# A change to a kernel

A Trainium2 kernel in raw Bass. Each change is traced through the code before it is run; then its result is given, and at the end why.

## The inputs

From the reference program:

~~~python
D_MODEL = 1024
BATCH = 1
SEQ = 512
DEPTH = 2
N_MIXERS = 2
HEAD_DIM = 64
A_Q_HEADS = 12
A_KV_HEADS = 4
A_GROUP = A_Q_HEADS // A_KV_HEADS
WINDOW = 128
BLOCK = 128
SPAN = BLOCK + 2 * WINDOW
B_HEADS = 12
GRID_W = 64
NB_ROWS_MAX = 8
NB_COLS = 16
MEM_HEADS = 4
MEM_LEN = 256
N_BUCKETS = 32
MAX_DISTANCE = 128
D_FF = -(-8 * D_MODEL // (3 * 256)) * 256
RMS_EPS = 1e-6
A_IN = (A_Q_HEADS + 2 * A_KV_HEADS + MEM_HEADS) * HEAD_DIM
B_IN = (3 * B_HEADS + MEM_HEADS) * HEAD_DIM
MIX_WIDTH = (A_Q_HEADS + MEM_HEADS) * HEAD_DIM
NEG = -1e30
DEPTH_2 = 1
CHUNK = 64
RWKV_HEAD_DIM = 64
RWKV_WIDTH = D_MODEL
RWKV_HEADS = RWKV_WIDTH // RWKV_HEAD_DIM
CONV_WIDTH = D_MODEL
CONV_KERNEL = 31
DECAY_LORA = D_MODEL // 16
A_LORA = D_MODEL // 16
V_LORA = D_MODEL // 32
G_LORA = D_MODEL // 8
D_FF_2 = -(-8 * D_MODEL // (3 * 256)) * 256
N_IN_COLS = 3 * RWKV_WIDTH + 2 * CONV_WIDTH + 2 * D_MODEL
LN_EPS = 1e-5
GN_EPS = 64e-5
_drawn_inputs = setup_inputs
def setup_inputs(seed=0):
    out = dict(first_inputs(seed))
    for name, value in second_inputs(seed + 1).items():
        if name != "x":
            out[name + "_2"] = value
    return out
def setup_inputs(seed=0):
    import zlib
    import numpy as np
    out = dict(_drawn_inputs(seed))
    spreads = {}
    factors = {'sink_a': 8.0,
     'post_ffn_norm_2': 3.04,
     'decay_w1_2': 3.373,
     'decay_w2_2': 3.676,
     'gn_w_2': 4.063,
     'gn_b_2': 48.262,
     'conv_b_2': 8.0,
     'conv_ln_b_2': 36.916,
     'conv_ln_w_2': 5.798}
    for name, (base, spread) in spreads.items():
        noise = np.random.default_rng([zlib.crc32(name.encode()), seed]).standard_normal(out[name].shape)
        drawn = base * np.exp(spread * noise) if base else spread * noise
        out[name] = __import__('jax').numpy.asarray(drawn.astype(out[name].dtype))
    for name, factor in factors.items():
        out[name] = (out[name] * factor).astype(out[name].dtype)
    return out
~~~

## The kernel

This version passes the check below. Parts that the changes do not touch are left out, as marked.

~~~python
import numpy as np
import concourse.bass as bass
from concourse import mybir
from contextlib import ExitStack
P = 128
D = 1024
KD = D // P
TOK = 512
NT = TOK // P
HD = 64
HEADS = 12
MEM = 256
# ... lines 13 to 15 left out
RH = D // HD
C = 64
NC = TOK // C
# ... lines 19 to 38 left out
    half = np.arange(P) // HD
# ... lines 40 to 42 left out
    half, exact = 16, 8
# ... lines 44 to 78 left out
M_STRICT, M_INCL, M_UP, M_LOW, M_EYE = 0, 1, 2, 3, 9
class Panel:
    def __init__(self, src, kc, scale=None, split=False):
        self.src, self.kc, self.scale, self.split = src, kc, scale, split
# ... lines 83 to 86 left out
def build(nc, t, out, scratch):
# ... lines 88 to 91 left out
    with ctx:
# ... lines 93 to 96 left out
        sg = Signals()
        base = 16512
        cursor = [base]
        def at(name, shape, offset, dt=f32):
            return nc.alloc_sbuf_tensor_at(name, shape, dt, offset=offset)
        def take(name, shape, dt=f32):
# ... lines 103 to 106 left out
        ident = take("ident", [P, P])
        head_ones = take("head_ones", [P, P])
        masks = take("masks", [P, 10, C])
# ... lines 110 to 120 left out
        decay_end = take("decay_end", [P, KD, NC])
# ... lines 122 to 129 left out
        x_off = cursor[0]
# ... lines 131 to 136 left out
        h_off = cursor[0]
# ... lines 138 to 141 left out
        big = cursor[0]
        unit = 16384
# ... lines 144 to 158 left out
        tok_out = at("tok_out", [P, 2, 8, HD], so + 6208 + 4608)
        rpb_raw = at("rpb_raw", [P, HEADS, 8, 32], so)
        mix_out = at("mix_out", [P, KD, TOK], big)
        mix_sq = at("mix_sq", [P, KD, TOK], big + unit)
        pre_sq = at("pre_sq", [P, KD, TOK], big + 2 * unit)
# ... lines 164 to 168 left out
        x_in = at("x_in", [P, NT, D], big)
        mem_in = at("mem_in", [P, 2, D], big + unit)
        vec_rows = at("vec_rows", [P, 4, P], big + unit + 8192)
        memT = at("memT", [P, KD, MEM], big + 2 * unit)
        mem_sq = at("mem_sq", [P, KD, MEM], big + 2 * unit + 8192)
        mem_t = at("mem_t", [P, KD, MEM], big + 3 * unit)
        u_r, u_k, u_v, u_w, u_kk, u_b = (at(f"u_{n}", [P, KD, TOK], big + i * unit)
# ... lines 176 to 192 stand in the diff
        g2 = at("g2", [P, D], o_mem)
        gate_t = [u_b[:, i, :] for i in range(2)]
        z_t = [z_stage[:, i, :] for i in range(2)]
        lora_t = [u_b[:, 4 + i, :] for i in range(2)]
        end = max(ro, ffo + 8192, so + 12288 + 3072 + 2048)
        assert end <= nc.sbuf_usable_end, (end, nc.sbuf_usable_end)
        ps = ctx.enter_context(nc.psum_tensor("ps", [P, 8, 512], f32))
# ... lines 200 to 206 left out
        def linear(name, version, per_group=1):
            l = Linear(name, version, per_group)
            linears.append(l)
# ... lines 210 to 286 left out
        def units(layer):
            lst = []
            for tile in range(8):
                for e in range(2):
                    for blk in range(NT):
# ... lines 292 to 295 left out
                            u["from"] = (e, qmT[:, tile - 6, :])
# ... lines 297 to 300 left out
                        elif layer == 0:
                            head = 2 * tile + e
                            par, i = (head // 3) % 2, (head // 6) * 3 + head % 3
# ... lines 304 to 313 left out
                        else:
# ... lines 315 to 317 left out
                            u["from"] = (e, qT[:, tile, :])
# ... lines 319 to 325 left out
                            for w in (blk, blk + 1):
                                w0 = max(0, 128 * w - 64)
                                n = min(TOK, 128 * w + 64) - w0
                                u["v"].append((w0 - s0, n, vtok[0:n, w, vc:vc + HD]))
                        lst.append(u)
# ... lines 331 to 337 left out
        V_FIRST = {"mv0": 0, "mv1": 2, "v0": 4, "v1": 6, "end": 12}
        block = ctx.enter_context(nc.Block())
        loaded_at, count = [], [0] * 4
        for p, pan in enumerate(panels):
            count[p % 4] += 32 if pan.split else 16
            loaded_at.append(count[p % 4])
# ... lines 344 to 358 stand in the diff
        def parts(kind, half, i, bank):
# ... lines 360 to 374 stand in the diff
            eng.wait_ge(bank_out[2 * (m % 4) + half], m // 4 + 1)
        def product_out(eng, kind, i):
            half_out(eng, kind, i, 0)
            half_out(eng, kind, i, 1)
        vec_loads = []
        i = 0
        while i < len(VECS):
            name = VECS[i]
            cnt = VECS.count(name)
            if name == "r_k_2":
                rows = t[name][0].rearrange("(c e) n -> c (e n)", e=2)
            else:
                a = t[name] if len(t[name].shape) == 2 else t[name][0]
                rows = a.rearrange("v (c p) -> (v c) p", p=P)
# ... lines 389 to 406 left out
        def scale_by_decay(dve, c):
# ... lines 408 to 414 left out
            nc.vector.tensor_tensor(u_k[:, c, :], u_k[:, c, :], inv, ALU.mult).then_inc(sg["k_tilde"], 1)
        @block.sync
        def _(sp):
# ... lines 418 to 420 left out
            for p, pan in enumerate(panels):
# ... lines 422 to 457 left out
                dst = raw[:, p % 4, 0:pan.kc, :]
                if pan.split:
                    sp.dma_start(dst[:, :, 0:64], pan.src[0]).then_inc(loaded[p % 4], 16)
                    sp.dma_start(dst[:, :, 64:128], pan.src[1]).then_inc(loaded[p % 4], 16)
                else:
                    sp.dma_start(dst, pan.src).then_inc(loaded[p % 4], 16)
# ... lines 464 to 470 left out
        def _(pool):
# ... lines 472 to 493 left out
            def attention(layer):
# ... lines 495 to 502 left out
                def widen(tile):
                    for e in range(2):
                        b, src = ul[8 * tile + 4 * e]["from"]
                        ins = nc.gpsimd.tensor_scalar(q_wide[:, e, tile, :], src, head_ones[:, 64 * b:64 * b + 1], None, ALU.mult)
                    ins.then_inc(sg["q_wide_ready"], 1)
# ... lines 508 to 543 left out
            def b_of(c):
                pool.wait_ge(sg["rk_ready"], c + 1)
                nc.gpsimd.tensor_tensor(u_b[:, c, :], u_b[:, c, :], u_kk[:, c, :], ALU.mult).then_inc(sg["b_ready"], 1)
# ... lines 547 to 553 left out
            for i in range(3 * KD):
                split_lo(L["z"].p0 + i + 2)
                freed(pool, L["z"].g0 + i)
                dst = scratch["z"][i] if i < 2 * KD else scratch["conv"][i - 2 * KD]
                pool.dma_start(dst, z_t[i % 2]).then_inc(sg[f"z_out{i % 2}"], 16)
# ... lines 559 to 564 left out
                for c in EXP_SLOTS.get(i - 1, ()):
                    b_tilde_of(c)
            split_lo(L["rwkv_out"].p0 + 2)
            for par in range(2):
                pool.wait_ge(sg[f"bonus_out{par}"], 16 * KD // 2)
            pool.wait_ge(sg["w_sig"], KD)
# ... lines 571 to 592 stand in the diff
            for par in range(2):
                pool.wait_ge(sg[f"z_out{par}"], 16 * 3 * KD // 2)
            for c in range(KD):
                pool.dma_start(u_kk[:, c, :], scratch["z"][c]).then_inc(sg["merge_in"], 16)
                pool.dma_start(u_w[:, c, :], scratch["z"][KD + c]).then_inc(sg["merge_in"], 16)
                pool.dma_start(u_b[:, c, :], scratch["conv"][c]).then_inc(sg["merge_in"], 16)
            pool.dma_start(x_res[:, :, :], scratch["x"]).then_inc(sg["x_in_again"], 16)
            for c in range(KD):
                split_lo(L["rwkv_out"].p0 + c + 2)
                pool.wait_ge(sg["z_sig"], 2 * (c + 1))
                nc.gpsimd.tensor_tensor(u_b[:, c, :], u_b[:, c, :], u_w[:, c, :], ALU.mult).then_inc(sg["conv_gated"], 1)
# ... lines 604 to 606 left out
            add_residual("out2", u_r)
# ... lines 608 to 610 left out
        def _(act):
# ... lines 612 to 614 left out
            def link(ins):
                own[0] += 1
                ins.then_inc(sg["act_own"], 1)
                act.wait_ge(sg["act_own"], own[0])
            def split_hi(upto):
                while nxt[0] < min(upto, len(panels)):
# ... lines 621 to 628 left out
                    nc.scalar.activation(w_hi[p % 2][:, 0:pan.kc, :], raw[:, p % 4, 0:pan.kc, :],
                                         ACT.Copy).then_inc(hi_done, 1)
# ... lines 631 to 643 left out
            def squares(src, dst, ready, count, width=TOK):
                for c in range(KD):
                    act.wait_ge(ready, count + c + 1)
                    nc.scalar.activation(dst[:, c, 0:width], src[:, c, 0:width], ACT.Square).then_inc(sg["sq_ready"], 1)
# ... lines 648 to 670 left out
            def prenorm_late(version, x_count, gain, name):
                act.wait_ge(used, last_reader[version - 1])
                for c in range(KD):
                    act.wait_ge(sg["x_new"], x_count + c + 1)
                    nc.scalar.activation(h_hi[:, c, :], x_res[:, c, :], ACT.Copy, scale=gain(c)).then_inc(hh, 1)
# ... lines 676 to 678 left out
            def evac_squares(name, dst, sq, permuted=False):
                for i, b in groups(name):
# ... lines 681 to 685 left out
                    nc.scalar.activation(d, src, ACT.Copy).then_inc(bank_free[b], 1)
# ... lines 687 to 698 left out
            def attention(layer):
                b0 = NU * layer
                ul = U[layer]
                def out_of(i):
# ... lines 703 to 707 left out
                    rows = [m for _, m, _ in u["v"]]
# ... lines 709 to 741 left out
            def values(name, width=TOK):
                def turned(c):
                    act.wait_ge(sg["v_turned"], V_FIRST[name] + c + 1)
                    bank, c0 = 4 + 2 * (c % 2), c * P
# ... lines 746 to 749 left out
                    else:
                        dst = vtok[:, 0:NT, c0:c0 + P] if name == "v0" else mv[:, int(name[2]), :, c0:c0 + P]
# ... lines 752 to 805 left out
            for i, b in groups("lora"):
                if i % 2:
                    nc.scalar.activation(lora_t[0], ps[:, b, :], ACT.Copy).then_inc(bank_free[b], 1)
                    act.wait_ge(sg["lora_sum"], i // 2 + 1)
                    if i == 1:
                        nc.scalar.activation(lora_wa[0:64, :], lora_t[1][0:64, :], ACT.Tanh)
                        nc.scalar.activation(lora_wa[64:P, :], lora_t[1][64:P, :], ACT.Copy).then_inc(sg["lora_ready"], 1)
# ... lines 813 to 849 left out
            def decay_of(c):
# ... lines 851 to 857 left out
                nc.scalar.activation(decay_end[:, c, :], cum[:, :, C - 1], ACT.Exp, scale=-DECAY).then_inc(sg["decay"], 1)
            def staged(i, b):
                if i >= 2:
                    act.wait_ge(sg[f"z_out{i % 2}"], 16 * (i // 2))
                nc.scalar.activation(z_t[i % 2], ps[:, b, :], ACT.Copy).then_inc(bank_free[b], 1)
            def beside(i):
                if i == 2:
                    mean()
                if i == 5:
                    for c in range(KD):
                        act.wait_ge(sg["conv_centered"], c + 1)
                        nc.scalar.activation(u_w[:, c, :], u_kk[:, c, :], ACT.Square).then_inc(sg["conv_sq"], 1)
# ... lines 870 to 882 left out
                for c in W_SLOTS.get(i, ()):
                    w_of(c)
                for c in EXP_SLOTS.get(i, ()):
                    decay_of(c)
            act.wait_ge(sg["x_out"], 16)
            for i, b in groups("z"):
                staged(i, b)
                beside(i)
            act.wait_ge(used, last_reader[8])
            high(9, u_w)
            for i, b in groups("conv_out"):
                staged(2 * KD + i, b)
                beside(2 * KD + i)
# ... lines 896 to 914 stand in the diff
                    nc.scalar.activation(u_k[:, c, :], u_r[:, c, :], ACT.Square).then_inc(sg["y_sq"], 1)
                if c >= 2 and c < KD + 2:
                    act.wait_ge(sg["y_sq_sums"], c - 1)
                    if c >= 4:
                        act.wait_ge(sg["y_rec"], c - 3)
                    nc.scalar.activation(head_stat[:, c % 2, 0, 0:8], ps[:, (6, 2)[c % 2], 0:8], ACT.Sqrt,
                                         scale=1.0 / HD, bias=eps[:, 2:3]).then_inc(sg["y_std"], 1)
            act.wait_ge(sg["merge_in"], 16 * 3 * KD)
            for c in range(KD):
                act.wait_ge(sg["t_ready"], n["t"] + c + 1)
                nc.scalar.activation(h_hi[:, c, :], u_r[:, c, :], ACT.Copy).then_inc(hh, 1)
                for gate in (u_kk, u_w):
# ... lines 927 to 936 left out
            for i in range(NT):
                act.wait_ge(sg["out_t"], i + 1)
                nc.scalar.activation(out_s[:, i, 0:512], ps[:, i, :], ACT.Copy).then_inc(sg["out_ready0"], 1)
        @block.vector
        def _(dve):
            n = {"rms": 0, "spread": 0, "hid": 0, "step": 0, "post": 0, "gate": 0, "pre": 0}
            own = [0]
            def link(ins):
                own[0] += 1
                ins.then_inc(sg["dve_own"], 1)
                dve.wait_ge(sg["dve_own"], own[0])
# ... lines 948 to 954 left out
            def sum_squares(sq):
                for c in range(KD - 1):
                    n["post"] += 1
                    dve.wait_ge(sg["post_sq"], n["post"])
                    if c:
                        dve.wait_ge(sg["sum_step"], n["step"])
                        nc.vector.tensor_tensor(sq[:, 0, :], sq[:, 0, :], sq[:, c, :], ALU.add).then_inc(sg["sum_step"], 1)
                        n["step"] += 1
                n["post"] += 1
            def low(version, src, gain=None, width=TOK):
                for c in range(KD):
                    dve.wait_ge(hh, KD * version + c + 1)
                    a, hi, lo = src[:, c, 0:width], h_hi[:, c, 0:width].bitcast(f32), h_lo[:, c, 0:width]
                    if gain:
                        nc.vector.scalar_tensor_tensor(lo, a, gain(c), hi, ALU.mult, ALU.subtract).then_inc(hl, 1)
                    else:
                        nc.vector.tensor_tensor(lo, a, hi, ALU.subtract).then_inc(hl, 1)
            def low_of_chunk(version, src, gain, c):
                dve.wait_ge(hh, KD * version + c + 1)
                nc.vector.scalar_tensor_tensor(h_lo[:, c, :], src[:, c, :], gain(c), h_hi[:, c, :].bitcast(f32),
                                               ALU.mult, ALU.subtract).then_inc(hl, 1)
            def sum_pre(c):
                n["pre"] += 1
                dve.wait_ge(sg["pre_sq"], n["pre"])
                if c:
# ... lines 980 to 982 left out
                    ins = nc.vector.tensor_tensor(o, pre_sq[:, c, :], a, ALU.add)
                    if c < KD - 1:
                        link(ins)
                    else:
                        ins.then_inc(sg["pre_sum"], 1)
            def residual(post, late=None):
# ... lines 989 to 993 left out
                for c in range(KD + 4):
                    if post and c < KD:
                        freed(dve, L[name].g0 + c)
                        nc.vector.scalar_tensor_tensor(src[:, c, :], src[:, c, :], gain(c), ps[:, 5, :],
                                                       ALU.mult, ALU.mult).then_inc(sg["post_scaled"], 1)
# ... lines 999 to 1086 left out
            for i, e in enumerate((EPS_RMS, EPS_LN, EPS_GN)):
                ins = nc.vector.memset(eps[:, i:i + 1], e)
# ... lines 1089 to 1172 left out
            for i in range(3 * KD):
# ... lines 1174 to 1177 left out
                nc.vector.scalar_tensor_tensor(u[:, c, 1:TOK], ps[:, g % 4, 0:TOK - 1], vec("mu_rkv_2", c, which),
                                               u[:, c, 1:TOK], ALU.mult, ALU.add).then_inc(bank_free[g % 4], 1)
                conv(6)
            conv(len(conv_steps))
            def add_up(src, ready):
                acc = ps[:, 6, :]
                for c in range(1, KD):
# ... lines 1185 to 1187 left out
                    ins = nc.vector.tensor_tensor(o, src[:, c, :], a, ALU.add)
                    if c < KD - 1:
                        link(ins)
                ins.then_inc(sg["conv_sum"], 1)
# ... lines 1192 to 1222 left out
            def bonus_of(c):
# ... lines 1224 to 1226 left out
                nc.vector.tensor_tensor(tmp_flat[4 + c % 2], u_v[:, c, :], ps[:, 7, :], ALU.mult).then_inc(sg["bonus_v"], 1)
# ... lines 1228 to 1240 left out
            for i in (0, 2):
                ins = nc.vector.memset(tmp[i][:, :, 0:1], 1.0)
            ins.then_inc(sg["temps_free"], 1)
            dve.wait_ge(sg["starts_loaded"], 16)
            for c in range(KD + 2):
                if c < KD:
                    dve.wait_ge(sg["w_sig"], c + 1)
                    nc.vector.tensor_tensor_scan(u_w[:, c, :], starts[:, :], u_w[:, c, :], 0.0, ALU.mult, ALU.add
                                                 ).then_inc(sg["cum_ready"], 1)
                if c >= 2:
                    scale_by_decay(dve, c - 2)
            for par in range(2):
# ... lines 1253 to 1302 stand in the diff
                    dve.wait_ge(sg["y_sums"], c + 1)
                    nc.vector.scalar_tensor_tensor(u_r[:, c, :], ps[:, 4 + c % 2, :], -1.0 / HD, u_r[:, c, :], ALU.mult,
                                                   ALU.add).then_inc(sg["y_centered"], 1)
                if 2 <= c < KD + 2:
                    k = c - 2
                    dve.wait_ge(sg["y_std"], k + 1)
# ... lines 1309 to 1311 left out
                if c >= 4:
                    k = c - 4
                    y = u_r[:, k, :]
                    dve.wait_ge(sg["y_spread"], k + 1)
                    nc.vector.scalar_tensor_tensor(y, y, vec("gn_w_2", k), ps[:, (3, 7)[k % 2], :], ALU.mult, ALU.mult
# ... lines 1317 to 1322 left out
                    nc.vector.tensor_tensor(y, y, ps[:, k % 2, :], ALU.mult).then_inc(sg["t_ready"], 1)
            low(10, u_r)
            for c in range(KD):
# ... lines 1326 to 1332 left out
                nc.vector.tensor_tensor(u_kk[:, c, :], u_kk[:, c, :], u_b[:, c, :], ALU.add).then_inc(sg["t_ready"], 1)
# ... lines 1334 to 1340 left out
        def _(pe):
            n = {"sum": 0, "hid": 0, "post": 0, "t": 0, "copies": 0, "sq": 0, "step": 0, "out": 0, "pre": 0}
            def chunk_sums(src, first, last, blocks=NT):
                for j in range(blocks):
                    ins = nc.tensor.matmul(ps[:, 4, j:j + 1], src[:, j * P:(j + 1) * P], ones_col[:, 0:1],
                                           start=(first and j == 0), stop=(last and j == blocks - 1))
                if last:
                    n["sum"] += 1
                    ins.then_inc(sg["sums_done"], 1)
# ... lines 1350 to 1380 left out
            def project(name, width=TOK, between=None):
                l = L[name]
                for i in range(l.groups):
# ... lines 1384 to 1386 left out
                    for q in range(l.per_group):
# ... lines 1388 to 1392 left out
                        for k in range(pan.kc):
# ... lines 1394 to 1404 left out
                            first, end = q == 0 and k == 0, q == l.per_group - 1 and k == pan.kc - 1
# ... lines 1406 to 1474 left out
            def values(name, width=TOK):
                l = L[name]
                def turn(c):
# ... lines 1478 to 1482 left out
                    bank = 4 + 2 * (c % 2)
# ... lines 1484 to 1596 left out
            def beside(i):
# ... lines 1598 to 1617 left out
                for c in W_SLOTS.get(i, ()):
                    pre_w(c)
            project("z", between={i: (lambda i=i: beside(i)) for i in range(2 * KD)})
            project("conv_out", between={i: (lambda i=i: beside(2 * KD + i)) for i in range(KD)})
            pe.wait_ge(*reader[0])
# ... lines 1623 to 1629 stand in the diff
                for half in range(2):
                    bank = banks[half]
                    if m >= 4:
# ... lines 1633 to 1720 stand in the diff
            pe.wait_ge(sg["g2_loaded"], 16)
            def gate(c):
                nc.tensor.matmul(ps[:, c % 2, :], g2[:, c * P:(c + 1) * P], lora_g[:, :], start=True, stop=True
                                 ).then_inc(sg["gate_done"], 1)
            for c in range(KD + 3):
                if c < KD:
                    if c >= 2:
                        pe.wait_ge(sg["y_centered"], c - 1)
                    nc.tensor.matmul(ps[:, 4 + c % 2, :], head_ones[:, :], u_r[:, c, :], start=True, stop=True
                                     ).then_inc(sg["y_sums"], 1)
                if 2 <= c < KD + 2:
# ... lines 1732 to 1735 left out
                    for j in range(NT):
                        last = nc.tensor.matmul(ps[:, (6, 2)[k % 2], 2 * j:2 * j + 2], u_k[:, k, j * P:(j + 1) * P], head_ones[:, 0:P:HD],
# ... lines 1738 to 1774 left out
def kernel(**inputs):
# ... lines 1776 to 1792 left out
    for name, shape in (("tvec", (HEADS, 16, 512)), ("rpb_rows", (16, 8 * (HEADS * 8 * 31 + 16) + 16)), ("x", (P, KD, TOK)), ("z", (2 * KD, P, TOK)),
                        ("conv", (KD, P, TOK)), ("bonus", (KD, P, TOK))):
        scratch[name] = nc.dram_tensor("scratch_" + name, shape, f32, kind="Internal").ap()
# ... lines 1796 to 1799 left out
~~~

## The check

Each version is built for the chip and then run in the instruction-level simulator with its race detector on. The run must end, and the outputs must be finite and agree with the reference within bounds. A version can fail by a data race, a semaphore race, a deadlock, NaN or inf, wrong values, a read of memory that it has not written, or a refusal by the build. The simulator fills memory that was never written with NaN and refuses most reads of bytes that still belong to an earlier tile. The race detector takes semaphore waits and drains, with what follows from them, as order. Queue order serves between TensorE's matmuls and transposes, except in the row-tile case below; on another engine it does not order a compute instruction's write after an earlier compute instruction's read, whatever the distance. It also counts as data races, when nothing orders them, two engines on one PSUM bank and 32-partition quadrant, reads included; two matmuls from different row tiles of one tiling mode into one bank and quadrant; and two Pool instructions in which different Q7 cores both read or both write the same 16 partitions, the cores being counted from each operand's start partition. A wait on an engine's compute instruction covers its earlier compute instructions. Most reads of SBUF or PSUM bytes last written under another tensor's name are refused, padding included.

## Change 1, to the kernel above

~~~diff
--- before.py
+++ after.py
@@ -176,17 +176,13 @@
                                          for i, n in enumerate(("r", "k", "v", "w", "kk", "b")))
         ro = big + 6 * unit
         wk = {}
-        o = h_off
-        for n, shape in (("lab_eye", [P, RH, 2 * C]), ("triT", [P, RH, 2 * C]), ("lak", [P, 2, RH, C]),
-                         ("mrbk", [P, 2, RH, C])):
+        for n, shape, o in (("lab_eye", [P, RH, C], h_off), ("triT", [P, 2, RH, C], h_off + 4096),
+                            ("tri", [P, RH, C], h_off + 12288), ("z", [P, RH, C], h_off + 16384),
+                            ("lak", [P, RH, C], h_off + 20480), ("xx", [P, 2, RH, C], h_off + 24576),
+                            ("mrbk", [P, 2, 2, RH, C], x_off), ("bk", [P, 2, RH, C], x_off + 16384),
+                            ("uv", [P, 2, 2, RH, C], big + 3 * unit)):
             wk[n] = at("wk_" + n, shape, o)
-            o += 8192
-        wk["bk"] = at("wk_bk", [P, 2, RH, C], x_off)
-        wk["tri"] = at("wk_tri", [P, RH, C], x_off + 8192)
-        wk["z"] = at("wk_z", [P, RH, C], x_off + 12288)
-        wk["uv"] = at("wk_uv", [P, 2, RH, C], big + 3 * unit)
-        wk["xx"] = at("wk_xx", [P, RH, C], big + 3 * unit + 8192)
-        state = at("state", [P, KD, 2 * HD], big + 3 * unit + 12288)
+        state = at("state", [P, KD, HD], x_off + 24576)
         tmp = [at(f"tmp{i}", [P, NC, C + 1], x_off + 2112 * i) for i in range(10)]
         starts = at("starts", [P, TOK], x_off + 2112 * 10)
         z_stage = at("z_stage", [P, 2, TOK], x_off + 2112 * 10 + 2048)
@@ -344,15 +340,31 @@
         lora = L["lora"]
         def freed(eng, g):
             eng.wait_ge(bank_free[g % 4], g // 4 + 1)
+        LEVELS = 5
+        def inverse(j):
+            first = [[("labT", j), ("lakT", j)], [("v", j)], [("mr", (j, 0))], [("tri_first", j)]]
+            for l in range(1, LEVELS + 1):
+                first.append([("z", (j, l))])
+                first.append([("tri", (j, l)), ("triT", (j, l))] if l < LEVELS else [("triT", (j, l))])
+            return first
+        def chain(j):
+            return [(k, i) for i in (2 * j, 2 * j + 1) for k in ("x", "u", "ys")]
         products = []
-        for j in range(NC // 2):
-            products += [(k, j) for k in ("labT", "lakT", "mrbT", "mrkT", "v", "b_tok", "k_tok", "tri_first")]
-            for l in range(1, 6):
-                products += [("z", (j, l)), ("tri", (j, l)), ("triT", (j, l))]
-                if l == 1:
-                    products += [("lv", j)]
-            for i in (2 * j, 2 * j + 1):
-                products += [("x", i), ("u", i), ("ys", i)]
+        for j in range(NC // 2 + 1):
+            here = inverse(j) if j < NC // 2 else []
+            beside = {}
+            if j < NC // 2:
+                beside = {2: [("mr", (j, 1))], 4: [], 12: [("lv", j)]}
+            if j:
+                if j < NC // 2:
+                    after = (0, 3, 5, 7, 9, 11)
+                    for k, p in zip(after, chain(j - 1)):
+                        beside[k] = beside.get(k, []) + [p]
+                    beside[4] = [("bk", (j - 1, 0)), ("bk", (j - 1, 1))]
+                else:
+                    products += [("x", 2 * j - 2), ("bk", (j - 1, 0)), ("bk", (j - 1, 1))] + chain(j - 1)[1:]
+            for k, group in enumerate(here):
+                products += group + beside.get(k, [])
         product_at = {p: m for m, p in enumerate(products)}
         def side(block):
             return slice(64 * block, 64 * block + 64)
@@ -360,15 +372,16 @@
             hs = slice(8 * half, 8 * half + 8)
             src = ps[:, bank, :].rearrange("p (h n) -> p h n", n=C)
             if kind == "u":
-                return [(wk["uv"][side(i % 2), i % 2, hs, :], src[side(i % 2)])]
-            if kind in ("tri", "lv"):
-                return [(wk[{"lv": "xx"}.get(kind, kind)][:, hs, :], src)]
+                return [(wk["uv"][side(i % 2), i // 2 % 2, i % 2, hs, :], src[side(i % 2)])]
+            if kind == "tri":
+                return [(wk["tri"][:, hs, :], src)]
             if kind == "triT":
-                by_chunk = ps[:, bank, :].rearrange("p (c b s) -> p c b s", b=2, s=C)
-                return [(wk["triT"][side(cb), 8 * half + e:8 * half + 8:2, C * cb:C * cb + C], by_chunk[side(e), :, cb, :])
-                        for cb in range(2) for e in range(2)]
-            name, other = {"v": ("uv", 1), "b_tok": ("bk", 0), "k_tok": ("bk", 1)}[kind]
-            return [(wk[name][side(cb ^ other), cb, hs, :], src[side(cb)]) for cb in range(2)]
+                return [(wk["triT"][:, i[0] % 2, hs, :], src)]
+            if kind == "lv":
+                return [(wk["xx"][:, i % 2, hs, :], src)]
+            if kind == "bk":
+                return [(wk["bk"][:, i[1], hs, :], src)]
+            return [(wk["uv"][side(1 - cb), i % 2, cb, hs, :], src[side(1 - cb)]) for cb in range(2)]
         bank_out = [sg[f"bank_out{i}"] for i in range(8)]
         def half_out(eng, kind, i, half):
             m = product_at[(kind, i)]
@@ -571,22 +584,18 @@
             pool.wait_ge(sg["b_tilde"], KD)
             pool.wait_ge(sg["k_tilde"], KD)
             pool.dma_start(g2[:, :], t["g_2_2"][0]).then_inc(sg["g2_loaded"], 16)
-            nc.gpsimd.memset(wk["lab_eye"][:, :, :], 0.0)
-            nc.gpsimd.memset(wk["triT"][:, :, :], 0.0).then_inc(sg["cleared"], 1)
             for j in range(NC // 2):
-                for half in range(2):
-                    half_out(pool, "labT", j, half)
-                    for cb in range(2):
-                        w = wk["lab_eye"][side(cb), half::2, C * cb:C * cb + C]
-                        ins = nc.gpsimd.tensor_tensor(w, w, masks[side(cb), M_EYE:M_EYE + 1, :].broadcast_to([64, 8, C]), ALU.add)
-                    ins.then_inc(sg["lab_eye"], 1)
+                for e in range(2):
+                    half_out(pool, "labT", j, e)
+                    w = wk["lab_eye"][:, e::2, :]
+                    nc.gpsimd.tensor_tensor(w, w, masks[:, M_EYE:M_EYE + 1, :].broadcast_to([P, 8, C]), ALU.add
+                                            ).then_inc(sg["lab_eye"], 1)
                 pool.wait_ge(sg["lab_eye"], 2 * j + 2)
                 for half in range(2):
-                    for cb in range(2):
-                        b = (side(cb), slice(8 * half, 8 * half + 8), slice(C * cb, C * cb + C))
-                        ins = nc.gpsimd.tensor_tensor(wk["triT"][b], wk["lab_eye"][b],
-                                                      masks[side(cb), M_UP:M_UP + 1, :].broadcast_to([64, 8, C]), ALU.mult)
-                    ins.then_inc(sg["triT_first"], 1)
+                    hs = slice(8 * half, 8 * half + 8)
+                    nc.gpsimd.tensor_tensor(wk["triT"][:, j % 2, hs, :], wk["lab_eye"][:, hs, :],
+                                            masks[:, M_UP:M_UP + 1, :].broadcast_to([P, 8, C]), ALU.mult
+                                            ).then_inc(sg["triT_first"], 1)
             product_out(pool, "ys", NC - 1)
             for c in range(KD):
                 pool.dma_start(u_v[:, c, :], scratch["bonus"][c]).then_inc(sg["bonus_in"], 16)
@@ -896,19 +905,20 @@
             for par in range(2):
                 act.wait_ge(sg[f"bonus_out{par}"], 16 * KD // 2)
             act.wait_ge(sg["x_out"], 16)
-            act.wait_ge(sg["cleared"], 2)
+            for par in range(2):
+                act.wait_ge(sg[f"z_out{par}"], 16 * 3 * KD // 2)
             for m, (kind, i) in enumerate(products):
-                if kind not in ("v", "b_tok", "k_tok", "tri", "triT", "lv", "u", "ys"):
-                    continue
-                act.wait_ge(sg["product_done"], 2 * m + 2)
-                bank = 2 * (m % 4) + 1
-                if kind == "ys":
-                    nc.scalar.activation(u_r[:, :, i * C:(i + 1) * C], ps[:, bank, :].rearrange("p (c n) -> p c n", n=C),
-                                         ACT.Copy).then_inc(bank_out[bank], 1)
-                    continue
-                for dst, src in parts(kind, 1, i, bank):
-                    ins = nc.scalar.activation(dst, src, ACT.Copy)
-                ins.then_inc(bank_out[bank], 1)
+                for half in range(2):
+                    bank = 2 * (m % 4) + half
+                    if kind == "ys" and half == 0:
+                        act.wait_ge(sg["product_done"], 2 * m + 1)
+                        nc.scalar.activation(u_r[:, :, i * C:(i + 1) * C], ps[:, bank, :].rearrange("p (c n) -> p c n", n=C),
+                                             ACT.Copy).then_inc(bank_out[bank], 1)
+                    if kind in ("v", "bk", "triT", "lv", "u") or (kind == "tri" and half == 1):
+                        act.wait_ge(sg["product_done"], 2 * m + half + 1)
+                        for dst, src in parts(kind, half, i, bank):
+                            ins = nc.scalar.activation(dst, src, ACT.Copy)
+                        ins.then_inc(bank_out[bank], 1)
             for c in range(KD + 3):
                 if c < KD:
                     act.wait_ge(sg["y_centered"], c + 1)
@@ -1253,50 +1263,45 @@
                 dve.wait_ge(sg[f"bonus_out{par}"], 16 * KD // 2)
             dve.wait_ge(sg["x_out"], 16)
             dve.wait_ge(sg["b_tilde"], KD)
-            nc.vector.memset(wk["lak"][:, :, :, :], 0.0)
-            nc.vector.memset(wk["uv"][:, :, :, :], 0.0)
-            nc.vector.memset(state[:, :, :], 0.0).then_inc(sg["cleared"], 1)
-            dve.wait_ge(sg["cleared"], 2)
+            for par in range(2):
+                dve.wait_ge(sg[f"z_out{par}"], 16 * 3 * KD // 2)
+            nc.vector.memset(state[:, :, :], 0.0).then_inc(sg["state_clear"], 1)
             def heads(bank, r):
                 return ps[r, bank, :].rearrange("p (h n) -> p h n", n=C)
             def mask(i, r):
                 return masks[r, i:i + 1, :].broadcast_to([r.stop - r.start, 8, C])
+            dve.wait_ge(sg["state_clear"], 1)
             for m, (kind, i) in enumerate(products):
-                banks = (2 * (m % 4), 2 * (m % 4) + 1)
                 for half in range(2):
                     hs = slice(8 * half, 8 * half + 8)
-                    if half == 1 and kind not in ("labT", "lakT", "mrbT", "mrkT", "tri_first", "z", "x"):
-                        continue
-                    dve.wait_ge(sg["product_done"], 2 * m + half + 1)
-                    bank = banks[half]
-                    if kind in ("labT", "lakT", "mrbT", "mrkT"):
-                        for cb in range(2):
-                            block = cb if kind in ("labT", "mrbT") else 1 - cb
-                            r = side(block)
-                            if kind == "labT":
-                                dst = wk["lab_eye"][r, half::2, C * cb:C * cb + C]
-                            else:
-                                dst = wk["lak" if kind == "lakT" else "mrbk"][r, cb, half::2, :]
-                            mk = M_STRICT if kind in ("labT", "lakT") else M_INCL
-                            ins = nc.vector.tensor_tensor(dst, heads(bank, r), mask(mk, r), ALU.mult)
-                    elif kind in ("tri_first", "z"):
-                        mk, dst = (M_LOW, wk["tri"]) if kind == "tri_first" else (M_LOW + i[1], wk["z"])
-                        ins = nc.vector.tensor_tensor(dst[:, hs, :], heads(bank, slice(0, P)), mask(mk, slice(0, P)), ALU.mult)
+                    bank = 2 * (m % 4) + half
+                    whole = slice(0, P)
+                    if kind in ("labT", "lakT", "mr", "tri_first", "z"):
+                        dve.wait_ge(sg["product_done"], 2 * m + half + 1)
+                        mk, dst = {"labT": (M_STRICT, wk["lab_eye"][:, half::2, :]), "lakT": (M_STRICT, wk["lak"][:, half::2, :]),
+                                   "tri_first": (M_LOW, wk["tri"][:, hs, :])}.get(kind, (None, None))
+                        if kind == "mr":
+                            mk, dst = M_INCL, wk["mrbk"][:, i[0] % 2, i[1], half::2, :]
+                        if kind == "z":
+                            mk, dst = M_LOW + i[1], wk["z"][:, hs, :]
+                        nc.vector.tensor_tensor(dst, heads(bank, whole), mask(mk, whole), ALU.mult).then_inc(bank_out[bank], 1)
+                    elif kind == "tri" and half == 0:
+                        dve.wait_ge(sg["product_done"], 2 * m + 1)
+                        for dst, src in parts(kind, 0, i, bank):
+                            ins = nc.vector.tensor_copy(dst, src)
+                        ins.then_inc(bank_out[bank], 1)
                     elif kind == "x":
+                        dve.wait_ge(sg["product_done"], 2 * m + half + 1)
                         if half == 0:
                             product_out(dve, "lv", i // 2)
                         r = side(i % 2)
-                        ins = nc.vector.tensor_tensor(wk["xx"][r, hs, :], heads(bank, r), wk["xx"][r, hs, :], ALU.add)
-                    elif kind == "ys":
-                        for e in range(2):
-                            s = state[side(e), :, HD * e:HD * e + HD]
-                            link(nc.vector.tensor_tensor(s, s, heads(bank, side(e)), ALU.add))
-                            ins = nc.vector.tensor_tensor(s, s, decay_end[side(e), :, i:i + 1].broadcast_to([64, KD, C]),
-                                                          ALU.mult)
-                    else:
-                        for dst, src in parts(kind, 0, i, bank):
-                            ins = nc.vector.tensor_copy(dst, src)
-                    ins.then_inc(bank_out[bank], 1)
+                        x = wk["xx"][r, i // 2 % 2, half::2, :]
+                        nc.vector.tensor_tensor(x, heads(bank, r), x, ALU.add).then_inc(bank_out[bank], 1)
+                    elif kind == "ys" and half == 1:
+                        dve.wait_ge(sg["product_done"], 2 * m + 2)
+                        link(nc.vector.tensor_tensor(state[:, :, :], state[:, :, :], heads(bank, whole), ALU.add))
+                        nc.vector.tensor_tensor(state[:, :, :], state[:, :, :], decay_end[:, :, i:i + 1].broadcast_to([P, KD, HD]),
+                                                ALU.mult).then_inc(bank_out[bank], 1)
             product_out(dve, "ys", NC - 1)
             for c in range(KD + 4):
                 if c < KD:
@@ -1623,7 +1628,7 @@
             pe.wait_ge(sg["w_sig"], KD)
             pe.wait_ge(sg["b_tilde"], KD)
             pe.wait_ge(sg["k_tilde"], KD)
-            pe.wait_ge(sg["cleared"], 2)
+            pe.wait_ge(sg["state_clear"], 1)
             all_freed("conv_out")
             for m, (kind, i) in enumerate(products):
                 banks = (2 * (m % 4), 2 * (m % 4) + 1)
@@ -1633,88 +1638,102 @@
                         pe.wait_ge(bank_out[bank], m // 4)
                     c_of = range(4 * half, 4 * half + 4)
                     h_of = range(8 * half, 8 * half + 8)
-                    if kind in ("v", "b_tok", "k_tok"):
-                        src = {"v": u_v, "b_tok": u_b, "k_tok": u_k}[kind]
-                        for c in c_of:
-                            last = nc.tensor.transpose(ps[:, bank, (c % 4) * P:(c % 4 + 1) * P],
-                                                       src[:, c, i * P:(i + 1) * P], ident[:, :])
-                    elif kind in ("labT", "lakT", "mrbT", "mrkT"):
-                        a, b = {"labT": (u_b, u_kk), "lakT": (u_k, u_kk), "mrbT": (u_b, u_r), "mrkT": (u_k, u_r)}[kind]
+                    both = [(h, cb) for h in h_of for cb in range(2)]
+                    def tile_of(h):
+                        return slice((h % 8) * C, (h % 8 + 1) * C)
+                    def tokens(j, cb):
+                        return slice((2 * j + cb) * C, (2 * j + cb + 1) * C)
+                    if kind == "v":
+                        for h, cb in both:
+                            rows = side(h % 2)
+                            last = nc.tensor.matmul(ps[side(1 - cb), bank, tile_of(h)], u_v[rows, h // 2, tokens(i, cb)],
+                                                    masks[rows, M_EYE, :], start=True, stop=True)
+                    elif kind == "bk":
+                        for h in h_of:
+                            rows = side(h % 2)
+                            for src, block in ((u_b, i[1]), (u_k, 1 - i[1])):
+                                last = nc.tensor.matmul(ps[side(block), bank, tile_of(h)], src[rows, h // 2, tokens(*i)],
+                                                        masks[rows, M_EYE, :], start=True, stop=True)
+                    elif kind in ("labT", "lakT"):
+                        src, other = {"labT": (u_b, 0), "lakT": (u_k, 1)}[kind]
                         for c in range(KD):
                             for cb in range(2):
-                                tk = slice((2 * i + cb) * C, (2 * i + cb + 1) * C)
-                                block = cb if kind in ("labT", "mrbT") else 1 - cb
-                                last = nc.tensor.matmul(ps[side(block), bank, c * C:(c + 1) * C], a[side(half), c, tk],
-                                                        b[side(half), c, tk], start=True, stop=True)
+                                tk = tokens(i, cb)
+                                last = nc.tensor.matmul(ps[side(cb ^ other), bank, c * C:(c + 1) * C], src[side(half), c, tk],
+                                                        u_kk[side(half), c, tk], start=True, stop=True)
+                    elif kind == "mr":
+                        tk = tokens(*i)
+                        for c in range(KD):
+                            for src, rows in ((u_b, i[1]), (u_k, 1 - i[1])):
+                                last = nc.tensor.matmul(ps[side(rows), bank, c * C:(c + 1) * C], src[side(half), c, tk],
+                                                        u_r[side(half), c, tk], start=True, stop=True)
                     elif kind == "tri_first":
                         pe.wait_ge(sg["lab_eye"], 2 * i + 2)
-                        for h in h_of:
-                            last = nc.tensor.matmul(ps[:, bank, (h % 8) * C:(h % 8 + 1) * C], wk["lab_eye"][:, h, :],
-                                                    masks[:, M_EYE, :], start=True, stop=True)
+                        for h, cb in both:
+                            last = nc.tensor.matmul(ps[side(cb), bank, tile_of(h)], wk["lab_eye"][side(cb), h, :],
+                                                    masks[side(cb), M_EYE, :], start=True, stop=True)
                     elif kind == "z":
                         j, l = i
                         half_out(pe, *(("tri_first", j) if l == 1 else ("tri", (j, l - 1))), half)
-                        for h in h_of:
-                            last = nc.tensor.matmul(ps[:, bank, (h % 8) * C:(h % 8 + 1) * C], wk["lab_eye"][:, h, :],
-                                                    wk["tri"][:, h, :], start=True, stop=True)
-                    elif kind == "tri":
+                        for h, cb in both:
+                            last = nc.tensor.matmul(ps[side(cb), bank, tile_of(h)], wk["lab_eye"][side(cb), h, :],
+                                                    wk["tri"][side(cb), h, :], start=True, stop=True)
+                    elif kind in ("tri", "triT"):
                         j, l = i
                         half_out(pe, "z", i, half)
                         if l == 1:
                             pe.wait_ge(sg["triT_first"], 2 * j + half + 1)
                         else:
                             half_out(pe, "triT", (j, l - 1), half)
-                        for h in h_of:
-                            last = nc.tensor.matmul(ps[:, bank, (h % 8) * C:(h % 8 + 1) * C], wk["triT"][:, h, :],
-                                                    wk["z"][:, h, :], start=True, stop=True)
-                    elif kind == "triT":
-                        half_out(pe, "tri", i, half)
-                        for c in c_of:
-                            last = nc.tensor.transpose(ps[:, bank, (c % 4) * P:(c % 4 + 1) * P],
-                                                       wk["tri"][:, 2 * c:2 * c + 2, :].rearrange("p h t -> p (h t)"), ident[:, :])
+                        for h, cb in both:
+                            a, b = wk["triT"][side(cb), j % 2, h, :], wk["z"][side(cb), h, :]
+                            if kind == "triT":
+                                a, b = b, a
+                            last = nc.tensor.matmul(ps[side(cb), bank, tile_of(h)], a, b, start=True, stop=True)
                     elif kind == "lv":
                         if half == 0:
                             product_out(pe, "lakT", i)
                         half_out(pe, "v", i, half)
+                        for h, cb in both:
+                            last = nc.tensor.matmul(ps[side(cb), bank, tile_of(h)], wk["lak"][side(1 - cb), h, :],
+                                                    wk["uv"][side(1 - cb), i % 2, cb, h, :], start=True, stop=True)
+                    elif kind == "x":
+                        cb = i % 2
+                        if i:
+                            half_out(pe, "ys", i - 1, 1)
+                        for c in range(KD):
+                            last = nc.tensor.matmul(ps[side(cb), bank, c * C:(c + 1) * C],
+                                                    u_kk[side(half), c, i * C:(i + 1) * C], state[side(half), c, :],
+                                                    start=True, stop=True)
+                    elif kind == "u":
+                        j, cb = i // 2, i % 2
+                        if half == 0:
+                            product_out(pe, "x", i)
+                        half_out(pe, "triT", (j, LEVELS), half)
                         for h in h_of:
-                            for cb in range(2):
-                                last = nc.tensor.matmul(ps[side(cb), bank, (h % 8) * C:(h % 8 + 1) * C],
-                                                        wk["lak"][:, cb, h, :], wk["uv"][:, cb, h, :], start=True, stop=True)
+                            last = nc.tensor.matmul(ps[side(cb), bank, tile_of(h)], wk["triT"][side(cb), j % 2, h, :],
+                                                    wk["xx"][side(cb), j % 2, h, :], start=True, stop=True)
                     else:
                         j, cb = i // 2, i % 2
-                        tk = slice(i * C, (i + 1) * C)
-                        if kind == "x":
-                            if i:
-                                half_out(pe, "ys", i - 1, 0)
-                            for c in c_of:
-                                last = nc.tensor.matmul(ps[side(cb), bank, (c % 4) * P:(c % 4 + 1) * P], u_kk[:, c, tk],
-                                                        state[:, c, :], start=True, stop=True)
-                        elif kind == "u":
-                            if half == 0:
-                                y_bank = 2 * ((m + 1) % 4) + 1
-                                pe.wait_ge(bank_out[y_bank], (m + 1) // 4)
-                                for c in range(KD):
-                                    nc.tensor.matmul(ps[:, y_bank, c * C:(c + 1) * C], state[:, c, :], u_r[:, c, tk],
-                                                     start=(c == 0), stop=False)
-                            half_out(pe, "x", i, half)
-                            half_out(pe, "triT", (j, 5), half)
-                            half_out(pe, "lv", j, half)
-                            for h in h_of:
-                                last = nc.tensor.matmul(ps[side(cb), bank, (h % 8) * C:(h % 8 + 1) * C],
-                                                        wk["triT"][:, h, C * cb:C * cb + C], wk["xx"][:, h, :],
+                        if half == 0:
+                            product_out(pe, "mr", (j, cb))
+                            for c in range(KD):
+                                for e in range(2):
+                                    nc.tensor.matmul(ps[side(e), bank, c * C:(c + 1) * C], state[side(e), c, :],
+                                                     u_r[side(e), c, i * C:(i + 1) * C], start=(c == 0), stop=False)
+                            product_out(pe, "u", i)
+                            product_out(pe, "v", j)
+                        else:
+                            product_out(pe, "bk", (j, cb))
+                        for h in range(RH):
+                            c, e = h // 2, h % 2
+                            dst = ps[side(e), bank, c * C:(c + 1) * C]
+                            if half == 1:
+                                last = nc.tensor.matmul(dst, wk["bk"][:, cb, h, :], wk["uv"][:, j % 2, cb, h, :],
                                                         start=True, stop=True)
-                        else:
-                            product_out(pe, "u", i)
-                            for k2 in (("v", "b_tok", "k_tok"), ("mrbT", "mrkT"))[half]:
-                                product_out(pe, k2, j)
-                            for h in range(RH):
-                                c, e = h // 2, h % 2
-                                dst = ps[side(e), bank, c * C:(c + 1) * C]
-                                if half == 0:
-                                    last = nc.tensor.matmul(dst, wk["bk"][:, cb, h, :], wk["uv"][:, cb, h, :], start=True, stop=True)
-                                else:
-                                    last = nc.tensor.matmul(dst, wk["uv"][:, cb, h, :], wk["mrbk"][:, cb, h, :],
-                                                            start=False, stop=(c == KD - 1))
+                            else:
+                                last = nc.tensor.matmul(dst, wk["uv"][:, j % 2, cb, h, :], wk["mrbk"][:, j % 2, cb, h, :],
+                                                        start=False, stop=(c == KD - 1))
                     last.then_inc(sg["product_done"], 1)
             for m in range(len(products) - 4, len(products)):
                 product_out(pe, *products[m])
~~~

### Trace

1. The diff, in order.
 - Layout: `lab_eye` [P,16,64], `triT` [P,2,16,64], `tri`, `z`, `lak` and `xx` fill h_off to h_off+32768. `mrbk` is at x_off, `bk` at x_off+16384, `state` at x_off+24576, `uv` at big+3*unit.
 - Product list: `inverse`, `chain` and `beside` interleave the chain of j-1 with the inverse of j. `mr` and `bk` are new kinds.
 - `parts`: new destinations.
 - Pool: the memsets go; the `lab_eye` and `triT` operations become whole-height.
 - ACT: `z_out` waits in place of `cleared`; both halves of most copies.
 - DVE: `state_clear`, full-height masks, half-height `state`.
 - PE: 64-row matmuls for almost every kind. Identity matmuls replace transposes in `v` and `bk`.

2. Space and aliases. `mrbk` is 2*2*16*64*4 = 16384 B, `bk` 8192 B, `state` 8*64*4 = 2048 B, so `state` ends at x_off+26624. `z_stage` spans x_off+23168 to x_off+27264 and so overlaps `bk` and `state`. Are its DMA reads finished? There are 24 stores, 12 per parity, 192 increments each, and both ACT and DVE wait `16 * 3 * KD // 2` = 192. `starts` (x_off+21120 to 23168) is read by the DVE scan and overwritten by ACT in `bk`. ACT first waits `product_done`, PE first waits `state_clear`, and that DVE memset comes after the scans. Closed. `uv` is 16384 B, exactly the range of `u_w`. PE waits `b_tilde` and `k_tilde`, and the first writer of `uv` follows PE. Closed by those waits as far as the printed lines show.

3. Is anything read before it is written, with the memsets gone? `lab_eye` gets heads half::2 from `labT`, over 128 partitions. `triT[:, j%2]` is written whole by Pool. For `uv`, `v` writes side(1-cb) and `u` writes side(cb), so both sides of `[:, j%2, cb]` exist before `ys`, which waits `product_out(pe, "u", i)` and `product_out(pe, "v", j)`. `lv` fills all of `xx[:, j%2]`. `mr` writes side(i[1]) from `u_b` and the other side from `u_k`, in one bank, and the mask covers all 128 partitions. No byte is left unwritten.

4. Product order. `inverse(j)` has 4+10 = 14 groups. For j=0 the order is labT, lakT, v, mr(0,0), mr(0,1), tri_first, z, tri, triT, and so on, with lv after group 12. For j=1, x(0) follows group 0, u(0) group 3, both bk group 4, ys(0) group 5, x(1) group 7, u(1) group 9, ys(1) group 11. At j=4 `products += [x 6, bk, bk] + chain(3)[1:]`. Every wait names an earlier product. x(0) waits on nothing of a previous `ys`; x(1) waits `half_out(pe, "ys", 0, 1)`, and ys(0) is earlier. No cycle.

5. Does each bank half get exactly one increment per product? labT, lakT, mr, tri_first, z and x: DVE for both. v, bk, triT, lv and u: ACT for both. tri: DVE half 0, ACT half 1. ys: ACT half 0, DVE half 1. So `m // 4 + 1` holds for each of the eight banks. DVE and ACT never read one bank for the same half.

6. Reuse of buffers. `bk` (one buffer per cb) is rewritten by ACT after `product_done` of a later product than the `ys` that read it; PE completes in order. `triT` level 1 is overwritten by ACT half by half after `triT(j,1)` half h finishes, and `tri(j,1)` came before it. Pool rewrites `triT[j%2]` only after labT of j, which PE issues after u of j-2. `z`, `tri`, `lak` and `xx` close in the same way through PE's earlier reads.

7. Row tiles in the block-diagonal kinds. `tri_first`, `z`, `tri`, `triT` and `u` take rows side(cb) and write partitions side(cb), so the two row tiles land in different quadrants. `lv` takes side(1-cb) and writes side(cb): one row tile per output side. `labT`, `lakT`, `mr` and `x` take rows side(half), and the bank also depends on half, so each bank sees one row tile. `ys` half 0 has state[side(e)] into side(e), then 128-row matmuls, which are another tiling mode. All closed by these indices.

8. Row tiles in `v`. The lines are `rows = side(h % 2)` and `nc.tensor.matmul(ps[side(1 - cb), bank, tile_of(h)], u_v[rows, h // 2, tokens(i, cb)], masks[rows, M_EYE, :], start=True, stop=True)`. Product 2 with half 0 uses bank 4 and h = 0..7.
 - h=0, cb=0: rows 0-63, output partitions 64-127, columns 0-63.
 - h=0, cb=1: rows 0-63, output partitions 0-63.
 - h=1, cb=0: rows 64-127, output partitions 64-127, columns 64-127 of the same bank 4.
 K is 64 and M is 64 for all of them, so one tiling mode. The first and third come from row tiles 0 and 64 and write one bank and the same quadrants 2 and 3.

9. Does something order them? Between them stands no wait: `last.then_inc(sg["product_done"], 1)` comes only after the whole half, and the only wait before is `bank_out` for m >= 4. Queue order does not serve across row tiles. The Trainium skill's PSUM page says that different row tiles may not access one bank at the same time, that software must keep them apart, and that two such writes into one bank and quadrant raise the collision error. Disjoint columns do not help, since the rule goes by bank and quadrant. The old `v` used `nc.tensor.transpose` over all 128 rows and so had a single row tile.

10. `bk` repeats it: `rows = side(h % 2)` alternates while `ps[side(block), bank, ...]` receives both parities. For h=0, `u_b` writes side(i[1]) from row tile 0; for h=1, `u_b` writes it from row tile 64.

11. Would an earlier refusal hide this? Both operands of each new matmul start at the same partition, 0 or 64; outputs start at 0 or 64; M is 64 and N is 64. Pool touches only SBUF. The DVE `x` add has one PSUM and one SBUF input. In value terms each identity matmul gives tokens by head dimension, as `uv` and `bk` need, so no wrong operand is seen.

12. Weighing. Waits, counts, layout and coverage close. The fault is in `v`, the third product, on every schedule: head 0 and head 1 from different row tiles into bank 4, partitions 64-127, with nothing between. `bk` follows with the same fault. The forecast is a data race reported on PSUM.

Verdict before the run: it fails with a data race (chance of passing: 6 in 100).

### Result

The version failed with a data race.

~~~text
PsumBankConflict: PSUM bank conflict (core 0): PE WRITE(ps) and the earlier PE WRITE(ps) both use PSUM bank 4, partitions 64-95, and nothing orders them: the earlier instruction is PE instruction #7386 and engine PE is only synchronized with PE instructions through #7321. PSUM collision: two Tensor Engine matmuls from different row tiles (stationary operands at SBUF partitions 0 and 64, tiling mode 64x64) write the same PSUM bank quadrant (partitions 64-127 and 64-127) without ordering. The PE array runs different row tiles of one tiling mode concurrently; on trn2 this is NRT error 1004 (PSUM_COLLISION) at 4 or more fp32 columns per matmul and silently wrong sums at 1-2 columns.
Prior Instruction I-18198 :  PE Matmult out=[dt.float32@ps_set+264192:[[4096, 64], [1, 64]]] in=[dt.float32@masks_51_set+576:[[640, 64], [1, 64]], dt.float32@u_v_109_set:[[4096, 64], [1, 64]]] start_tensor_calc=True stop_tensor_calc=True tile_size=(64, 64) tile_position=(0, 64) 
Current Instruction I-18200 :  PE Matmult out=[dt.float32@ps_set+264256:[[4096, 64], [1, 64]]] in=[dt.float32@masks_51_set+41536:[[640, 64], [1, 64]], dt.float32@u_v_109_set+262144:[[4096, 64], [1, 64]]] start_tensor_calc=True stop_tensor_calc=True tile_size=(64, 64) tile_position=(64, 64) 
~~~

## Trying a fix

Steps 8 to 10 found this fault. PE #7386, reading `u_v` and `masks` at partition 64, meets an unordered write by row tile 0 in bank 4: tile positions (64, 64) and (0, 64), PSUM partitions 64-127. `bk` repeats it. Choosing each bank by head parity cures both.

~~~diff
--- before.py
+++ after.py
@@ -381,6 +381,6 @@
                 return [(wk["xx"][:, i % 2, hs, :], src)]
             if kind == "bk":
-                return [(wk["bk"][:, i[1], hs, :], src)]
-            return [(wk["uv"][side(1 - cb), i % 2, cb, hs, :], src[side(1 - cb)]) for cb in range(2)]
+                return [(wk["bk"][:, i[1], half::2, :], src)]
+            return [(wk["uv"][side(1 - cb), i % 2, cb, half::2, :], src[side(1 - cb)]) for cb in range(2)]
         bank_out = [sg[f"bank_out{i}"] for i in range(8)]
         def half_out(eng, kind, i, half):
@@ -1645,14 +1645,15 @@
                         return slice((2 * j + cb) * C, (2 * j + cb + 1) * C)
                     if kind == "v":
-                        for h, cb in both:
-                            rows = side(h % 2)
-                            last = nc.tensor.matmul(ps[side(1 - cb), bank, tile_of(h)], u_v[rows, h // 2, tokens(i, cb)],
-                                                    masks[rows, M_EYE, :], start=True, stop=True)
+                        for c in range(KD):
+                            for cb in range(2):
+                                last = nc.tensor.matmul(ps[side(1 - cb), bank, c * C:(c + 1) * C],
+                                                        u_v[side(half), c, tokens(i, cb)],
+                                                        masks[side(half), M_EYE, :], start=True, stop=True)
                     elif kind == "bk":
-                        for h in h_of:
-                            rows = side(h % 2)
+                        for c in range(KD):
                             for src, block in ((u_b, i[1]), (u_k, 1 - i[1])):
-                                last = nc.tensor.matmul(ps[side(block), bank, tile_of(h)], src[rows, h // 2, tokens(*i)],
-                                                        masks[rows, M_EYE, :], start=True, stop=True)
+                                last = nc.tensor.matmul(ps[side(block), bank, c * C:(c + 1) * C],
+                                                        src[side(half), c, tokens(*i)],
+                                                        masks[side(half), M_EYE, :], start=True, stop=True)
                     elif kind in ("labT", "lakT"):
                         src, other = {"labT": (u_b, 0), "lakT": (u_k, 1)}[kind]
@@ -1694,5 +1695,5 @@
                         if half == 0:
                             product_out(pe, "lakT", i)
-                        half_out(pe, "v", i, half)
+                            product_out(pe, "v", i)
                         for h, cb in both:
                             last = nc.tensor.matmul(ps[side(cb), bank, tile_of(h)], wk["lak"][side(1 - cb), h, :],
~~~

Each `v` and `bk` bank now receives one row tile, `side(half)`. The copies scatter its eight heads to `half::2`, and `lv` waits for both halves of `v`, since its contiguous heads need both parities; `ys` already waits for both. Matmul and increment counts and space stay the same. The main risk is a later fault hidden by this early stop, perhaps in buffers aliased through left-out lines or in the accumulation of `ys`. Chance of passing: 82 in 100.

The patched version passed the check.

The run confirms that parity banks with one row tile each remove the race; the `bk` hunk was not tested alone, and the patched version was not run on a chip. The patch cures the fault and keeps the change. The added wait of `lv` half 0 for `v` half 1 takes no overlap away: PE has already waited for that copy through `bank_out` when it issued the product four places after `v`, and `lv` comes later still. The cause misplaces "PE #7386": the message calls that the earlier instruction, the row tile 0 write.

## Why change 1 failed

The rule comes from the message and from the PSUM page of the Trainium skill: different row tiles of one mode may not write one bank and quadrant at the same time, and disjoint columns do not help. In the old kernel `nc.tensor.transpose` took all 128 rows, so one row tile fed the bank.

A chip would be harmed: the outputs are 64 fp32 columns wide, and error 1004 was measured at 4 or more.

The trace in hindsight. The forecast of the trace was right. Step 8 decided it by listing head 0 and head 1 with their rows, output side and bank, and step 9 supplied the missing order. Step 1 has a slip that decides nothing: it calls `state` half-height, but `state` keeps all 128 partitions and its free dimension shrinks from [KD, 2 * HD] to [KD, HD], as step 2's size of 2048 B shows. Step 10's second fault, in `bk`, is real by the same rule, though the run stopped at `v`; the patched version removes it with `side(half)`. The patched version keeps the product order, layout and bank counts, so its pass supports steps 2 to 6 in the simulator. Step 2 rested partly on left-out lines, as it said.

To carry over. When full-height transposes are replaced by 64-row matmuls, list for each PSUM bank and quadrant which operand start partitions feed it. If both 0 and 64 do in one tiling mode with no wait or drain between, order the two row tiles with a wait on completion or an explicit drain, or, as here, split the heads over banks by parity and move the destination slices and the readers' waits with them.
